# A change to a kernel

A Trainium2 kernel in raw Bass. Each change is traced through the code before it is run; then its result is given, and at the end why.

## The inputs

From the reference program:

~~~python
D_MODEL = 1024
BATCH = 1
SEQ = 1024
DEPTH = 1
DEC_BATCH = 8
DEC_SEQ = 8
PAST_LEN = 8192
PAGE_SIZE = 128
N_META = 16
H_R = 8
HD_R = 64
C_R = H_R * HD_R
D_W_LORA = 64
D_A_LORA = 64
D_G_LORA = 128
P_R = 3 * C_R + D_W_LORA + D_A_LORA + D_G_LORA
LNX_EPS = 64e-5
H_A = 8
H_KV = 4
HD_A = 64
C_A = H_A * HD_A
C_KV = H_KV * HD_A
H_IDX = 8
D_IDX = 64
TOPK_MAX = 256
P_A = C_A + 2 * C_KV + H_IDX * D_IDX + H_IDX + D_IDX
ROPE_THETA = 500000.0
ROT_FRAC = 4
Q_BLOCK = 128
P_G = 2 * D_MODEL
N_IN = P_R + P_A + P_G
D_FF = ((8 * D_MODEL // 3 + 127) // 128) * 128
CONV_W = 3
RMS_EPS = 1e-6
kernel_name = 'hybrid_rwkv7_dsa_step'
~~~

The reference program's inputs, by name, type and shape:

~~~text
x_prompt: float32 [1, 1024, 1024]
x_sample: float32 [8, 8, 1024]
cache_k: float32 [1, 640, 128, 4, 64]
cache_v: float32 [1, 640, 128, 4, 64]
cache_kidx: float32 [1, 640, 128, 64]
state_rwkv: float32 [1, 8, 8, 64, 64]
state_rwkv_shift: float32 [1, 8, 1792]
state_ffn_conv: float32 [1, 8, 2, 2816]
page_table: int32 [8, 64]
meta_tokens: float32 [16, 1024]
norm1_g: float32 [1, 1024]
w_in: float32 [1, 1024, 5448]
rwkv_mu: float32 [1, 1792]
rwkv_w0: float32 [1, 512]
rwkv_w_w2: float32 [1, 64, 512]
rwkv_a0: float32 [1, 512]
rwkv_w_a2: float32 [1, 64, 512]
rwkv_w_g2: float32 [1, 128, 512]
rwkv_k_k: float32 [1, 512]
rwkv_k_a: float32 [1, 512]
rwkv_r_k: float32 [1, 8, 64]
rwkv_lnx_g: float32 [1, 512]
rwkv_lnx_b: float32 [1, 512]
w_br_rwkv: float32 [1, 512, 1024]
w_br_attn: float32 [1, 512, 1024]
w_out: float32 [1, 1024, 1024]
norm2_g: float32 [1, 1024]
w_up: float32 [1, 1024, 5632]
conv_w: float32 [1, 3, 2816]
conv_b: float32 [1, 2816]
w_down: float32 [1, 2816, 1024]
final_norm_g: float32 [1024]
~~~

## The kernel

This version passes the check below. Parts that the changes do not touch are left out, as marked.

~~~python
import concourse.bass as bass
from concourse import mybir
from contextlib import ExitStack
F32 = mybir.dt.float32
I32 = mybir.dt.int32
U32 = mybir.dt.uint32
ALU = mybir.AluOpType
ACT = mybir.ActivationFunctionType
AX = mybir.AxisListType
D = 1024
KD = D // 128
N_META, SEQ = 16, 1024
TP = N_META + SEQ
NSEQ, QS = 8, 8
TS = NSEQ * QS
R = TP + TS
BLOCKS = [(r, min(128, R - r)) for r in range(0, R, 128)]
NB = len(BLOCKS)
EPS = 1e-6
HD = 64
P_R, P_A = 1792, 1608
CQ, CK, CQI, CKI, CV, CWI = 0, 512, 768, 1280, 1344, 1600
PAST, PAGE, NPAGES, NPOOL = 8192, 128, 64, 640
TOPK = 256
# ... lines 25 to 140 stand in the diff
                        pe.transpose(PT[:, 4 + j, 0:n], H[0:n, b % 2, CQI + 128 * j:CQI + 128 * j + 128],
                                     ident[0:n, 0:n])
                    for j in range(2):
# ... lines 144 to 168 stand in the diff
                    c, s = (cs[0:n, b, j:j + 1, :].to_broadcast([n, 21, 8]) for j in range(2))
                    dve.tensor_tensor(t[0:n, 0], x1, c, ALU.mult)
                    dve.tensor_tensor(t[0:n, 1], x2, s, ALU.mult)
                    dve.tensor_tensor(t[0:n, 2], x2, c, ALU.mult)
                    dve.tensor_tensor(t[0:n, 3], x1, s, ALU.mult)
                    dve.drain()
                    dve.tensor_tensor(x1, t[0:n, 0], t[0:n, 1], ALU.subtract)
# ... lines 176 to 188 stand in the diff
    QB = [(i, min(128, TP - 128 * i), min(128 * (i + 1), TP)) for i in (8, 7, 6, 5, 4, 3, 2, 1, 0)]
    chunks = lambda m: [(c, min(512, m - c)) for c in range(0, m, 512)]
    SEL = [j for j, (_, _, m) in enumerate(QB) if m > TOPK]
    NS = len(SEL)
    NT = P_R // 128
    NU = 3 * (NT + 2 * D // 128)
    with ExitStack() as sc:
        sc.enter_context(nc.cleanup_on_exit())
        def sb(name, shape, dt=F32):
            return sc.enter_context(nc.sbuf_tensor(f"dp_{name}", shape, dt))
        NR = 6
        RL = sb("RL", [128, NR, 512])
        SCORE = sb("SCORE", [128, sum(x for _, _, x in QB)])
        EQ, CUM, ones = (sb(n, [128, TP]) for n in ("EQ", "CUM", "ones"))
# ... lines 203 to 211 left out
        W = sb("W", [128, 2, KD, 256])
# ... lines 213 to 217 left out
        PS = sc.enter_context(nc.psum_tensor("dp_PS", [128, 8, 512], F32))
        PTB = [PS[:, x].rearrange("p (e n) -> p e n", e=4) for x in (4, 6)]
        PO = PS[:, 5]
        names = ("small_in", "later_in", "dotted", "rectified", "weighted", "scored", "peaked", "expd", "normed", "tiled",
                 "untiled", "summed", "placed", "zeroed", "padded", "turned",
# ... lines 223 to 230 stand in the diff
        NH = len(HEADS)
        size = lambda u: (QB[HEADS[u][0]][2], 128 if u == 0 else QB[HEADS[u][0]][1])
        pieces = lambda j: [(c, w, h) for c, w in chunks(QB[j][2]) for h in (range(8) if j else (None,))]
        ORDER = [SEL[1], SEL[0]] + SEL[2:]
        dots0 = {j: sum(len(pieces(x)) for x in ORDER[:ORDER.index(j)]) for j in SEL}
        first_col = [sum(x for _, _, x in QB[:j]) for j in range(NQ)]
# ... lines 237 to 248 left out
        bank = lambda f: PS[:, (4, 6)[f % 2]] if f < AHEAD else PS[:, 7]
# ... lines 250 to 256 left out
        with nc.Block() as block:
            @block.sync
            def _(sp):
                def load(p):
                    if p >= 2:
                        sp.wait_ge(product, 6 * (p - 1))
                    sp.dma_start(W[:, p % 2], I["w_rw"][:, p]).then_inc(w_in[p % 2], 16)
                def sends(u):
# ... lines 265 to 267 left out
                    if j == 2 and t >= NT:
                        sp.wait_ge(copied, u + 1)
                        sp.dma_start(gates[t - NT], PX[:, t % 2, 0:R]).then_inc(gate_out[t % 2], 16)
                    if j == 2 and t < NT:
                        sp.wait_ge(mixed, t + 1)
                        sp.dma_start(PM_dram[t], PMT[:, t % 2]).then_inc(pm_out[t % 2], 16)
                def send_rows(j):
                    i, n, m = QB[j]
# ... lines 276 to 288 stand in the diff
                                     allow_slow_non_contiguous=True).then_inc(early_in, 16)
                for v in range(AHEAD):
                    sends(v)
                for x, team in enumerate(teams):
# ... lines 293 to 296 left out
                        send_rows(j - 1)
                send_rows(NQ - 1)
                for i in range(2):
# ... lines 300 to 305 stand in the diff
            @block.tensor
            def _(pe):
                def unit(f, first=0, end=KD):
                    t, j = f // 3, f % 3
                    if first == 0 and f % 6 == 0:
                        pe.wait_ge(w_in[t // 2 % 2], 16 * (t // 4 + 1))
                    if first == 0 and f >= 2:
                        pe.wait_ge(copied, f - 1 if f < AHEAD else f)
# ... lines 314 to 319 left out
                def dot(j, p):
# ... lines 321 to 330 left out
                    pe.matmul(PS[0:n, dots % 4, 0:w], T["QIT"][a:a + HD, h // 2, 128 * i:128 * i + n],
                              T["KIT"][a:a + HD, c:c + w], start=True, stop=True).then_inc(dotted, 1)
                def gather(p):
                    c, w, _ = pieces(0)[p]
                    dots = dots0[0] + p
                    pe.wait_ge(rectified, dots + 1)
                    pe.wait_ge(turned, 2)
# ... lines 338 to 341 left out
                def scores(x):
                    team = teams[x]
                    j, first = HEADS[team[0]]
# ... lines 345 to 361 left out
                def tile_up(u):
                    m, n = size(u)
                    tiles = tile0[u]
                    pe.wait_ge(normed, u + 1)
                    for t, k in groups(m):
                        if tiles >= 2:
                            pe.wait_ge(untiled, tiles - 1)
# ... lines 369 to 372 left out
                        last.then_inc(tiled, 1)
                        tiles += 1
                def values(team):
                    j, first = HEADS[team[0]]
# ... lines 377 to 387 left out
                    last.then_inc(summed, len(team))
                def packed_values():
# ... lines 390 to 399 left out
                    last.then_inc(summed, 1)
                for d, (j, p) in enumerate(all_pieces):
                    if d == 4:
                        pe.wait_ge(padded, 1)
                        pe.transpose(PS[:, 5, 0:16], WD[:, :], ident[0:16, 0:16]).then_inc(turned, 1)
# ... lines 405 to 413 left out
                pe.wait_ge(copied, AHEAD)
# ... lines 415 to 435 left out
            def _(act):
                def evacuate(u):
# ... lines 438 to 441 left out
                    if j == 0:
                        if t >= 2:
                            act.wait_ge(mixed, min(t - 1, NT))
                        if t >= NT + 2:
                            act.wait_ge(gate_out[t % 2], 16 * ((t - NT) // 2))
                        if 2 <= t < NT:
                            act.wait_ge(pm_out[t % 2], 16 * (t // 2))
# ... lines 449 to 463 left out
                    act.drain().then_inc(copied, 1)
                def rectify(j, p):
# ... lines 466 to 473 left out
                    act.activation(RL[0:n, dots % NR, 0:w], PS[0:n, dots % 4, 0:w], ACT.Relu).then_inc(rectified, 1)
                def exponential(u):
                    m, n = size(u)
                    act.wait_ge(peaked, u + 1)
                    act.activation(P[0:n, u % 4, 0:m], P[0:n, u % 4, 0:m], ACT.Exp,
                                   bias=npeak[0:n, u % 4:u % 4 + 1], scale=HD ** -0.5,
                                   accum_out=den[0:n, u % 4:u % 4 + 1])
                    act.drain().then_inc(expd, 1)
                def untile(u):
                    m, n = size(u)
                    if u >= 2:
                        act.wait_ge(summed, u - 1)
                    for b, (t, k) in enumerate(groups(m)):
                        act.wait_ge(tiled, tile0[u] + b + 1)
# ... lines 488 to 495 left out
                def place(j):
                    i, n, m = QB[j]
                    act.wait_ge(summed, 8 * j + 1)
                    if j >= 2:
                        act.wait_ge(ya_out[j % 2], 16 * (j // 2))
# ... lines 501 to 527 left out
            def _(pool):
                for i in range(2):
                    pool.memset(PX[:, i, 0:1], 0.0)
                pool.drain().then_inc(zeroed, 1)
                for t in range(NT):
                    px, pm = PX[:, t % 2], PMT[:, t % 2]
                    seqs = px[:, 1 + TP:].rearrange("p (b q) -> p b q", q=9)
                    later_rows = pm[:, TP:R].rearrange("p (b q) -> p b q", q=8)
                    pool.wait_ge(copied, 3 * t + 3)
                    pool.tensor_tensor(pm[:, 0:TP], pm[:, 0:TP], px[:, 0:TP], ALU.add)
                    pool.tensor_tensor(later_rows, later_rows, seqs[:, :, 0:8], ALU.add)
                    pool.drain().then_inc(mixed, 1)
                pool.wait_ge(masked, 1)
                for h in range(8):
                    pool.dma_start(P[16 * h:16 * h + 16, 3, :], SCORE[0:16, 0:TP]).then_inc(spread, 16)
            @block.vector
            def _(dve):
# ... lines 545 to 550 left out
                def weigh(j, p):
# ... lines 552 to 558 left out
                    else:
                        dve.wait_ge(rectified, dots + 1)
                        rl, wi = RL[0:n, dots % NR, 0:w], T["WI"][0:n, i, h:h + 1]
# ... lines 562 to 573 left out
                def tally(values, op, result):
                    for x, j in enumerate(SEL):
                        i, n, m = QB[j]
                        dve.tensor_scalar(EQ[0:n, 0:m], scored_of(j), values(n, x), None, op, ALU.add,
                                          accum_out=result[0:n, x:x + 1])
# ... lines 579 to 633 left out
                        dve.tensor_copy(index[half, :, y, :], T["QIT"][half, :, 1024:TP])
# ... lines 635 to 639 left out
                def peak_of(u):
# ... lines 641 to 646 left out
                    dve.tensor_tensor_reduce(out=P[0:n, s, 0:m], in0=scores_of(u)[0:n, 0:m], in1=mask,
                                             scale=1.0, scalar=-3.4e38, op0=ALU.add, op1=ALU.max,
                                             accum_out=peak[0:n, s:s + 1])
# ... lines 650 to 694 left out
def sample_scores(nc, I, E, low, PM_dram, SC, ident):
    NR = 4 * 4
    with ExitStack() as sc:
# ... lines 698 to 702 left out
        KT = sb("KT", [128, 2, 64, 128])
        RL = sb("RL", [128, 8, 512])
# ... lines 705 to 710 left out
        PS = sc.enter_context(nc.psum_tensor("ss_PS", [128, 4, 512], F32))
        PW = sc.enter_context(nc.psum_tensor("ss_PW", [128, 2, 512], F32))
# ... lines 713 to 721 left out
            def _(sp):
                for dst, src in ((low["wa2"][0:64, :], I["w_w2"]), (low["wa2"][64:128, :], I["w_a2"]),
                                 (low["vec"][:, 0:4, :], I["rvec"][:, 0:4, :]), (low["vec"][:, 5, :], I["rvec"][:, 4, :]),
                                 (low["vec"][:, 6, :], I["lnb"])):
                    sp.dma_start(dst, src).then_inc(low_in, 16)
                sp.wait_ge(woven, 4)
                sp.dma_start(low["PML"][:, :, :], PM_dram.rearrange("t p n -> p t n")[:, 12:14]).then_inc(low_in, 16)
                sp.wait_ge(own_placed, 1)
                for p in range(4):
                    sp.dma_start(SC[64 + 16 * p:64 + 16 * p + 16, HALF - QS:HALF],
                                 SCQ[32 * p:32 * p + 16, :]).then_inc(own_sent, 16)
                for p in range(4):
                    sp.wait_ge(placed, 4 * p + 4)
                    for t in range(4):
                        rows = SCT[32 * t:32 * t + 16, p % 2].rearrange("p r n -> p (r n)")
                        early, late = SC[16 * p:16 * p + 16, :], SC[64 + 16 * p:64 + 16 * p + 16, :]
                        if t < 2:
                            sp.dma_start(early[:, 2048 * t:2048 * t + 2048], rows).then_inc(sent[p % 2], 16)
                        elif t == 2:
                            sp.dma_start(early[:, 4096:HALF], rows[:, 0:HALF - 4096]).then_inc(sent[p % 2], 16)
                            sp.dma_start(late[:, 0:6144 - HALF], rows[:, HALF - 4096:]).then_inc(sent[p % 2], 16)
                        else:
                            sp.dma_start(late[:, 6144 - HALF:PAST - HALF], rows).then_inc(sent[p % 2], 16)
                sp.wait_ge(own_sent, 64)
                for i in range(2):
                    sp.wait_ge(sent[i], 2 * 80)
            @block.gpsimd
            def _(pool):
                for b in range(NSEQ):
                    if b >= 2:
                        pool.wait_ge(woven, b - 1)
                    pool.indirect_dma_start(
                        out=KX[:, b % 2, :], out_offset=None, in_=I["cache_kidx"],
                        in_offset=bass.IndirectOffsetOnAxis(ap=E["idx"][:, b:b + 1], axis=0)
                    ).then_inc(kx_in[b % 2], 16)
            @block.scalar
            def _(act):
                def weave(p):
                    for s in range(2):
                        act.wait_ge(kx_in[s], 16 * (p + 1))
                        if p >= 2:
                            act.wait_ge(turned, 16 * (p - 1))
                        act.activation(KXI[:, p % 2, :, s, :], KX[:, s, :].rearrange("p (o d) -> p o d", d=HD),
                                       ACT.Copy).then_inc(woven, 1)
                act.wait_ge(own_dotted, 1)
                act.activation(RLQ[:, :, :], PS[:, 0, 0:4 * QS].rearrange("p (a q) -> p a q", a=4),
                               ACT.Relu).then_inc(own_rectified, 1)
                weave(0)
                weave(1)
                for c in range(4 * NR):
                    act.wait_ge(dotted, c // 2 + 1)
                    if c >= 8:
                        act.wait_ge(weighted, c // 4 - 1)
                    act.activation(RL[:, c % 8, :], PS[:, c % 4, :], ACT.Relu).then_inc(rectified, 1)
                    if c % 16 == 7 and c // 16 < 2:
                        weave(c // 16 + 2)
                act.wait_ge(low_in, 96)
                act.activation(low["PML"][0:64, 0, :], low["PML"][0:64, 0, :], ACT.Tanh)
                act.activation(low["PML"][:, 1, :], low["PML"][:, 1, :], ACT.Sigmoid)
# ... lines 781 to 795 left out
                def turn(g):
                    p = g // 16
                    if g % 16 == 0:
                        pe.wait_ge(woven, 2 * p + 2)
                    if g >= 2:
                        pe.wait_ge(evacuated, g - 1)
                    for o in range(4):
                        last = pe.transpose(PK[:, g % 2, o, :],
                                            KXI[:, p % 2, 4 * (g % 16) + o, :, :].rearrange("p s d -> p (s d)"), ident[:, :])
                    last.then_inc(turned, 1)
# ... lines 806 to 870 left out
def rwkv_factors(nc, I, PM_dram, PM, low, F, PL):
# ... lines 872 to 876 left out
    with ExitStack() as sc:
# ... lines 878 to 883 left out
        ones = sb("ones", [128, 128])
# ... lines 885 to 890 left out
        PW, PA, PG = (W0, W1), (A0, A1), (G0, G1)
# ... lines 892 to 899 left out
        with nc.Block() as block:
            @block.sync
            def _(sp):
                rows = PM_dram.rearrange("t p n -> p t n")
                for dst, src in ((keep[:, :], I["keep"]), (hsum[:, :, :], I["hsum32"]), (hback[:, :, :], I["hback32"]),
                                 (g2[:, :], I["w_g2"]), (ones[:, :], I["ones_pair"])):
                    sp.dma_start(dst, src).then_inc(small_in, 16)
                sp.dma_start(PM[:, 4:8], rows[:, 4:8]).then_inc(k_in, 16)
                sp.dma_start(PM[:, 0:4], rows[:, 0:4]).then_inc(r_in, 16)
                sp.dma_start(PM[:, 8:12], rows[:, 8:12]).then_inc(v_in, 16)
# ... lines 910 to 991 left out
            def _(dve):
# ... lines 993 to 1026 left out
                for u in range(NV):
                    j, c, cols, w = at(u)
                    A, B = F["A"][:, c, cols], F["B"][:, c, cols]
# ... lines 1030 to 1050 left out
def rwkv_chunks(nc, I, PM, F, PL, s_out, ss_out, yr_dram, ident):
    with ExitStack() as sc:
# ... lines 1053 to 1074 left out
        G0, G1, C0, C1 = (sc.enter_context(nc.psum_tensor(f"rc_P{i}", [128, 512], F32)) for i in range(4))
# ... lines 1076 to 1082 left out
        (small_in, started, padded, gram, g_dve, g_act, w1_done, w1_read, wt_read, u_done, u_read, y_done, y_read,
         s_done, s_read, spread, ss_done, ss_read, ss_new, sent, ss_in, mean_done, centred, squared, var_done, var_read,
         deviated, rooted, back_done, gated, yr_ready) = (nc.alloc_semaphore(name=f"rc_{n}") for n in names)
# ... lines 1086 to 1101 left out
        before = lambda c: sum(levels(x) for x in range(c % 2, c, 2))
# ... lines 1103 to 1117 left out
            def _(sp):
                for dst, src in ((masks[:, :, :], I["masks"]), (seqm[:, :], I["seqm"]),
                                 (lng[:, :], I["lng"]), (pairs[:, :], I["ones_pair"]),
                                 (hsum[:, :, :], I["hsum"]), (hback[:, :, :], I["hback"])):
                    sp.dma_start(dst, src).then_inc(small_in, 16)
                sp.dma_start(SS[:, :, :, :], I["state"]).then_inc(ss_in, 16)
                sp.wait_ge(ss_new, 4)
                sp.dma_start(ss_out, SS[:, :, :, :]).then_inc(sent, 16)
                for b in range(LASTB):
                    c, w = YC[b]
                    sp.wait_ge(yr_ready, b + 1)
                    sp.dma_start(yr_dram[:, :, c:c + w], F["G"][:, :, c:c + w]).then_inc(sent, 16)
                sp.wait_ge(s_read, 17)
                sp.dma_start(s_out, ST[:, :, :]).then_inc(sent, 16)
                c, w = YC[LASTB]
                sp.wait_ge(yr_ready, LASTB + 1)
                sp.dma_start(yr_dram[:, :, c:c + w], F["G"][:, :, c:c + w]).then_inc(sent, 16)
                sp.wait_ge(sent, 16 * 7)
            @block.gpsimd
            def _(pool):
                pool.memset(ST[:, :], 0.0)
                pool.drain().then_inc(started, 1)
                pool.memset(XP[:, :], 0.0)
                pool.drain()
                r, w = row0(SHORT), width(SHORT)
                for i, src in enumerate((PM[:, 0:4], PM[:, 12:16], F["B"], PM[:, 4:8], PM[:, 8:12])):
                    pool.tensor_copy(XP[:, i, :, 0:w], src[:, :, r:r + w])
                pool.drain().then_inc(padded, 1)
# ... lines 1146 to 1556 left out
def tail(nc, I, S, SC_dram, gates, yr_dram, ya_dram, v_out, conv_out, y, ident):
    W = 368
    PW = TP - 2 * W
    HALF_F = NF // 2
    with ExitStack() as sc:
# ... lines 1562 to 1580 left out
        T = sb("T", [128, 2, 3, W + 2])
# ... lines 1582 to 1591 left out
        ones = sb("ones", [128, 128])
# ... lines 1593 to 1629 left out
        wm_in, g_in, xr_in, wu_in, wd_in, kv_in, y_out = (
            [nc.alloc_semaphore(name=f"tl_{n}{i}") for i in range(k)]
            for n, k in (("wm_in", 2), ("g_in", 4), ("xr_in", 2), ("wu_in", 2), ("wd_in", 3), ("kv_in", 4),
                         ("y_out", 2)))
# ... lines 1634 to 1641 left out
        use = {k: n for n, k in enumerate(order)}
        bank = lambda *k: RB[use[k] % 3]
# ... lines 1644 to 1647 left out
        with nc.Block() as block:
# ... lines 1649 to 1923 left out
            def _(act):
                def square(i):
                    n, t = i // KD, i % KD
                    if n < BY_PE and i >= 2:
                        act.wait_ge(sq_used, i - 1)
                    if n >= BY_PE and t == 0:
                        act.wait_ge(sq_used, sq_before(n))
                    if n >= BY_PE and t >= 3:
                        act.wait_ge(totalled, (LAST - 1) * (n - BY_PE) + t - 2)
                    act.wait_ge(x1_done, i + 1)
                    to = TOTAL[:, :] if n >= BY_PE and t == 0 else SQ[:, t % 2, :]
                    act.activation(to, X1[:, t, :], ACT.Square).then_inc(squared, 1)
                def root(n):
# ... lines 1937 to 1939 left out
                    act.activation(RS[:, :], PSUM_S[:, 0:W], ACT.Sqrt, bias=eps[:, 0:1],
                                   scale=1.0 / D).then_inc(rooted, 1)
# ... lines 1942 to 1993 left out
                def slot(s):
# ... lines 1995 to 2001 left out
                    if s >= 2 and s % 2 == 0 and s < 34:
# ... lines 2003 to 2006 left out
                        act.activation(P[:, h % 2, :], PSS[:, 0:NK], ACT.Exp, bias=st[:, h % 2, 1:2],
                                       scale=HD ** -0.5, accum_out=st[:, h % 2, 2:3])
# ... lines 2009 to 2053 left out
            def _(pool):
# ... lines 2055 to 2086 left out
            def _(dve):
# ... lines 2088 to 2136 left out
                def scale(n):
                    dve.wait_ge(rooted, n + 1)
                    dve.reciprocal(RS[:, :], RS[:, :])
                    dve.drain()
                    if n and n % 2 == 0:
                        dve.wait_ge(turned, 3 * n)
# ... lines 2143 to 2145 left out
                def lists():
# ... lines 2147 to 2160 left out
                    dve.wait_ge(spread, 32)
# ... lines 2162 to 2207 left out
                def slot(s):
# ... lines 2209 to 2226 left out
                    if s >= 4 and s % 2 == 0:
                        h = (s - 4) // 2
                        dve.wait_ge(summed, h + 1)
# ... lines 2230 to 2241 left out
                for g in range(3):
# ... lines 2243 to 2274 left out
                    if g >= 1:
                        first = BY_POOL if g == 1 else 0
# ... lines 2277 to 2302 left out
def program(nc, I, O, stop=99):
    ctx = ExitStack()
    with ctx:
        def sb(name, shape, dt=F32):
            return ctx.enter_context(nc.sbuf_tensor(name, shape, dt))
        def scratch(name, shape):
            return nc.dram_tensor(name, shape, F32).ap()
        ident = sb("ident", [128, 128])
        S = {"qT": scratch("qT", (128, 4, TS)), "kT": scratch("kT", (128, 2, TS)),
             "wi": scratch("wi", (TS, 8))}
        PM_dram = scratch("PM_dram", (P_R // 128, 128, R))
# ... lines 2314 to 2320 stand in the diff
            E = {"QB": se("QB", [128, 4, 64]), "KQ": se("KQ", [128, TS]), "wcol": se("wcol", [128, 4]),
                 "sel": se("sel", [128, 2, 32]), "pt": se("pt", [128, 8], I32), "half": se("half", [128, 1]),
                 "idx": se("idx", [128, 8], I32)}
            with ExitStack() as hold:
                def sh(name, shape):
                    return hold.enter_context(nc.sbuf_tensor(name, shape, F32))
# ... lines 2327 to 2339 stand in the diff
            with ExitStack() as hold:
                def sr(name, shape):
                    return hold.enter_context(nc.sbuf_tensor(name, shape, F32))
                early = sr("early", [128, 3 * 4 * R])
                F = {n: early[:, 4 * R * i:4 * R * i + 4 * R].rearrange("p (c r) -> p c r", c=4)
                     for i, n in enumerate(("B", "G", "RKK"))}
                PM = sr("PM", [128, 16, R])
                F["A"] = PM[:, 12:16]
                PL = sr("PL", [128, 4, 25])
# ... lines 2349 to 2362 stand in the diff
    half = HD // 8
    inv = f(500000.0) ** (-np.arange(half, dtype=f) / half)
    pos = np.concatenate([np.arange(TP), np.tile(PAST + np.arange(QS), NSEQ)]).astype(f)
    angle = pos[:, None] * inv.astype(f)[None, :]
    def by_block(a):
        out = np.zeros((NB * 128, half), f)
        out[:R] = a
        return out.reshape(NB, 128, half).transpose(1, 0, 2)
# ... lines 2371 to 2400 left out
def laid_out(a):
# ... lines 2402 to 2404 left out
    tiled = lambda w: w.reshape(-1, 128, w.shape[1]).transpose(1, 0, 2)
    dsa = a["w_in"][0][:, P_R:P_R + P_A]
    q = dsa[:, 0:512].reshape(D, 2, 2, 2, HD).transpose(0, 1, 3, 2, 4).reshape(D, 512)
    dsa = np.concatenate([q, dsa[:, 512:768], dsa[:, 1024:1536], dsa[:, 1544:1608], dsa[:, 768:1024],
                          dsa[:, 1536:1544]], 1)
    tiles = lambda w: w.reshape(-1, 128, w.shape[1] // 128, 128).transpose(1, 2, 0, 3)
    attn = a["w_br_attn"][0].reshape(2, 2, 2, HD, D).transpose(0, 2, 1, 3, 4).reshape(512, D)
    wb = np.stack([tiles(a["w_br_rwkv"][0]), tiles(attn)], 2)
    wu = np.stack([tiles(a["w_up"][0][:, :DFF]), tiles(a["w_up"][0][:, DFF:])], 3)
    x = np.concatenate([a["meta_tokens"], a["x_prompt"][0], a["x_sample"].reshape(TS, D)])
    vecs = [a[n][0].reshape(-1) for n in ("rwkv_w0", "rwkv_a0", "rwkv_k_k", "rwkv_k_a", "rwkv_r_k")]
    return {
        "x": x,
# ... lines 2418 to 2424 stand in the diff
        "cache_kidx": a["cache_kidx"].reshape(NPOOL * 2, PAGE // 2 * HD),
        "cache_kv": np.concatenate([a[n].reshape(NPOOL * PAGE, 256) for n in ("cache_k", "cache_v")], 1),
        "pt_half": pt[:, np.arange(128) // 2].T, "pt_query": np.repeat(pt, QS, 0),
        "mu": col(a["rwkv_mu"][0], 14),
        "shift": a["state_rwkv_shift"][0].reshape(NSEQ, 14, 128).transpose(2, 1, 0),
        "rvec": np.stack([col(v, 4) for v in vecs], 1),
        "lng": col(a["rwkv_lnx_g"][0], 4), "lnb": col(a["rwkv_lnx_b"][0], 4),
        "state": a["state_rwkv"][0].reshape(NSEQ, 4, 2, 64, 64).transpose(2, 4, 1, 0, 3).reshape(128, 4, NSEQ, 64),
# ... lines 2433 to 2435 left out
_OUTS = {"y": (R, D), "k": (R, 256), "v": (R, 256), "ki": (R, 64), "shift": (128, 14, 1 + NSEQ),
         "state_p": (128, 4, 64), "state_s": (128, 4, NSEQ, 64), "conv": (128, NF, 1 + NSEQ, 2)}
def kernel(**inputs):
# ... lines 2439 to 2451 left out
    y, k, v, ki, shift, sp, ss, conv = (np.asarray(got[f"out_{n}"]) for n in _OUTS)
    shift = shift.transpose(2, 1, 0).reshape(1 + NSEQ, P_R)
    sp = sp.reshape(2, 64, 4, 64).transpose(2, 0, 3, 1).reshape(1, 1, 8, 64, 64)
    ss = ss.reshape(2, 64, 4, NSEQ, 64).transpose(3, 2, 0, 4, 1).reshape(1, NSEQ, 8, 64, 64)
# ... lines 2456 to 2464 left out
~~~

## The check

Each version is built for the chip and then run in the instruction-level simulator with its race detector on. The run must end, and the outputs must be finite and agree with the reference within bounds. A version can fail by a data race, a semaphore race, a deadlock, NaN or inf, wrong values, a read of memory that it has not written, or a refusal by the build. The simulator fills memory that was never written with NaN and refuses most reads of bytes that still belong to an earlier tile.

## Change 1, to the kernel above

~~~diff
--- before.py
+++ after.py
@@ -25,116 +25,89 @@
 BIG = 1e30
 LOW, TAKEN = -3.0e38, -3.3e38
 DFF = 2816
-def norm(nc, ctx, K, tag, x, gain, xT, ident, ahead=()):
+def project_attention(nc, I, xT, ident, T, k_out, v_out, ki_out, S):
+    NC4 = P_A // 4
+    HALF_K = KD // 2
+    PIECES = [(0, 128), (128, 512), (512, R)]
     with ExitStack() as sc:
         sc.enter_context(nc.cleanup_on_exit())
-        X = sc.enter_context(nc.sbuf_tensor(f"{tag}_X", [128, 3, D], F32))
-        junk = sc.enter_context(nc.sbuf_tensor(f"{tag}_junk", [128, D], F32))
-        ss = sc.enter_context(nc.sbuf_tensor(f"{tag}_ss", [128, NB], F32))
-        mhalf = sc.enter_context(nc.sbuf_tensor(f"{tag}_mhalf", [128, 1], F32))
-        rs = sc.enter_context(nc.sbuf_tensor(f"{tag}_rs", [128, NB], F32))
-        g = sc.enter_context(nc.sbuf_tensor(f"{tag}_g", [128, KD], F32))
-        PS = sc.enter_context(nc.psum_tensor(f"{tag}_PS", [128, 2, KD, 128], F32))
-        loaded = [nc.alloc_semaphore(name=f"{tag}_loaded{i}") for i in range(3)]
-        g_in, summed, rooted, scaled, turned, stored = (
-            nc.alloc_semaphore(name=f"{tag}_{n}")
-            for n in ("g_in", "summed", "rooted", "scaled", "turned", "stored"))
+        W = sc.enter_context(nc.sbuf_tensor("pa_W", [128, 4, KD, NC4], F32))
+        X = sc.enter_context(nc.sbuf_tensor("pa_X", [128, 3, D], F32))
+        junk = sc.enter_context(nc.sbuf_tensor("pa_junk", [128, D], F32))
+        ss = sc.enter_context(nc.sbuf_tensor("pa_ss", [128, NB], F32))
+        rs = sc.enter_context(nc.sbuf_tensor("pa_rs", [128, NB], F32))
+        mhalf = sc.enter_context(nc.sbuf_tensor("pa_mhalf", [128, 1], F32))
+        ones = sc.enter_context(nc.sbuf_tensor("pa_ones", [128, 128], F32))
+        diag = sc.enter_context(nc.sbuf_tensor("pa_diag", [128, 2, 128], F32))
+        g = sc.enter_context(nc.sbuf_tensor("pa_g", [128, KD], F32))
+        H = sc.enter_context(nc.sbuf_tensor("pa_H", [128, 2, P_A], F32))
+        KID = sc.enter_context(nc.sbuf_tensor("pa_KID", [128, 2, 128], F32))
+        cs = sc.enter_context(nc.sbuf_tensor("pa_cs", [128, NB, 2, 8], F32))
+        t = sc.enter_context(nc.sbuf_tensor("pa_t", [128, 4, 21, 8], F32))
+        PG = sc.enter_context(nc.psum_tensor("pa_PG", [128, 4, 512], F32))
+        PT = sc.enter_context(nc.psum_tensor("pa_PT", [128, 12, 128], F32))
+        PR = sc.enter_context(nc.psum_tensor("pa_PR", [128, 512], F32))
+        written, loaded, w_in, x_in = (
+            [nc.alloc_semaphore(name=f"pa_{n}{i}") for i in range(k)]
+            for n, k in (("written", 2), ("loaded", 3), ("w_in", 5), ("x_in", 3)))
+        (g_in, ident_in, cs_in, gained, summed, rooted, gemm_done, copied, roped, turned, stored, spread) = (
+            nc.alloc_semaphore(name=f"pa_{n}")
+            for n in ("g_in", "ident_in", "cs_in", "gained", "summed", "rooted", "gemm_done", "copied", "roped",
+                      "turned", "stored", "spread"))
         with nc.Block() as block:
             @block.sync
             def _(sp):
-                sp.dma_start(g[:, :], gain.rearrange("(k p) -> p k", p=128),
+                def load_rows(b):
+                    r, n = BLOCKS[b]
+                    sp.dma_start(X[0:n, b % 3, :], I["x"][r:r + n, :]).then_inc(loaded[b % 3], 16)
+                def load_turned(i):
+                    lo, hi = PIECES[i]
+                    sp.dma_start(xT[:, :, lo:hi], I["xt"][:, :, lo:hi]).then_inc(x_in[i], 16)
+                sp.dma_start(g[:, :], I["norm1_g"].rearrange("(k p) -> p k", p=128),
                              allow_slow_non_contiguous=True).then_inc(g_in, 16)
+                load_turned(0)
+                for i in range(2):
+                    ks = slice(HALF_K * i, HALF_K * i + HALF_K)
+                    sp.dma_start(W[:, 0, ks, :], I["w_dsa"][:, 0, ks, :]).then_inc(w_in[i], 16)
+                load_rows(0)
+                sp.dma_start(W[:, 1], I["w_dsa"][:, 1]).then_inc(w_in[2], 16)
+                sp.dma_start(W[:, 2], I["w_dsa"][:, 2]).then_inc(w_in[3], 16)
+                load_rows(1)
+                sp.dma_start(W[:, 3], I["w_dsa"][:, 3]).then_inc(w_in[4], 16)
+                load_turned(1)
+                for j, c in enumerate((I["cos"], I["sin"])):
+                    sp.dma_start(cs[:, :, j, :], c).then_inc(cs_in, 16)
+                sp.dma_start(ident[:, :], I["ident"]).then_inc(ident_in, 16)
+                load_rows(2)
+                load_turned(2)
                 for b, (r, n) in enumerate(BLOCKS):
-                    if b >= 3:
-                        sp.wait_ge(turned, b - 2)
-                    sp.dma_start(X[0:n, b % 3, :], x[r:r + n, :]).then_inc(loaded[b % 3], 16)
-                    if 2 <= b and ahead:
-                        dst, src, arrived = ahead[b - 2]
-                        sp.dma_start(dst, src).then_inc(arrived, 16)
-                for dst, src, arrived in ahead[NB - 2:]:
-                    sp.dma_start(dst, src).then_inc(arrived, 16)
-            @block.scalar
-            def _(act):
-                for b, (r, n) in enumerate(BLOCKS):
-                    act.wait_ge(loaded[b % 3], 16 * (b // 3 + 1))
-                    act.activation(junk[0:n, :], X[0:n, b % 3, :], ACT.Square,
-                                   accum_out=ss[0:n, b:b + 1]).then_inc(summed, 1)
-                    act.drain()
+                    if b + 3 < NB:
+                        sp.wait_ge(summed, b + 1)
+                        load_rows(b + 3)
+                    sp.wait_ge(roped, b + 1)
+                    for dst, c, w in ((k_out, CK, 256), (v_out, CV, 256), (ki_out, CKI, 64)):
+                        sp.dma_start(dst[r:r + n, :], H[0:n, b % 2, c:c + w]).then_inc(written[b % 2], 16)
+                for i in range(2):
+                    sp.wait_ge(written[i], 48 * ((NB + 1 - i) // 2))
             @block.gpsimd
             def _(pool):
                 pool.memset(mhalf[:, :], -0.5)
+                pool.memset(ones[:, :], 1.0)
                 for b, (r, n) in enumerate(BLOCKS):
                     pool.wait_ge(summed, b + 1)
                     pool.tensor_scalar(rs[0:n, b:b + 1], ss[0:n, b:b + 1], 1.0 / D, EPS, ALU.mult, ALU.add)
                     pool.drain()
                     pool.tensor_tensor(rs[0:n, b:b + 1], rs[0:n, b:b + 1], mhalf[0:n, :],
                                        ALU.pow).then_inc(rooted, 1)
-            @block.vector
-            def _(dve):
-                dve.wait_ge(g_in, 16)
-                for b, (r, n) in enumerate(BLOCKS):
-                    dve.wait_ge(rooted, b + 1)
-                    dve.tensor_scalar(X[0:n, b % 3, :], X[0:n, b % 3, :], rs[0:n, b:b + 1], None,
-                                      ALU.mult).then_inc(scaled, 1)
-                    dve.wait_ge(turned, b + 1)
-                    dve.tensor_tensor(xT[:, :, r:r + n], PS[:, b % 2, :, 0:n],
-                                      g[:, :].rearrange("p (k a) -> p k a", a=1).to_broadcast([128, KD, n]),
-                                      ALU.mult).then_inc(stored, 1)
             @block.tensor
             def _(pe):
-                for b, (r, n) in enumerate(BLOCKS):
-                    pe.wait_ge(scaled, b + 1)
-                    if b >= 2:
-                        pe.wait_ge(stored, b - 1)
-                    for k in range(KD):
-                        last = pe.transpose(PS[:, b % 2, k, 0:n], X[0:n, b % 3, 128 * k:128 * k + 128],
-                                            ident[0:n, 0:n])
-                    last.then_inc(turned, 1)
-def dsa_project(nc, W, w_loaded, cos, sin, xT, ident, T, k_out, v_out, ki_out, S):
-    NC4 = P_A // 4
-    with ExitStack() as sc:
-        sc.enter_context(nc.cleanup_on_exit())
-        H = sc.enter_context(nc.sbuf_tensor("pa_H", [128, 2, P_A], F32))
-        KID = sc.enter_context(nc.sbuf_tensor("pa_KID", [128, 2, 128], F32))
-        cs = sc.enter_context(nc.sbuf_tensor("pa_cs", [128, NB, 2, 8], F32))
-        t = sc.enter_context(nc.sbuf_tensor("pa_t", [128, 4, 21, 8], F32))
-        PG = sc.enter_context(nc.psum_tensor("pa_PG", [128, 4, 512], F32))
-        PT = sc.enter_context(nc.psum_tensor("pa_PT", [128, 12, 128], F32))
-        written = [nc.alloc_semaphore(name=f"pa_written{i}") for i in range(2)]
-        cs_in, gemm_done, copied, roped, turned, stored, spilled = (
-            nc.alloc_semaphore(name=f"pa_{n}")
-            for n in ("cs_in", "gemm_done", "copied", "roped", "turned", "stored", "spilled"))
-        with nc.Block() as block:
-            @block.sync
-            def _(sp):
-                for j, c in enumerate((cos, sin)):
-                    sp.dma_start(cs[:, :, j, :], c).then_inc(cs_in, 16)
-                for b, (r, n) in enumerate(BLOCKS):
-                    sp.wait_ge(roped, b + 1)
-                    for dst, c, w in ((k_out, CK, 256), (v_out, CV, 256), (ki_out, CKI, 64)):
-                        sp.dma_start(dst[r:r + n, :], H[0:n, b % 2, c:c + w]).then_inc(written[b % 2], 16)
-                for i in range(2):
-                    sp.wait_ge(written[i], 48 * ((NB + 1 - i) // 2))
-                sp.wait_ge(stored, NB)
-                sp.dma_start(S["qT"], T["QT"][:, :, TP:R]).then_inc(spilled, 16)
-                sp.dma_start(S["kT"], T["KT"][:, :, TP:R]).then_inc(spilled, 16)
-                sp.dma_start(S["wi"], T["WI"][TP % 128:TP % 128 + TS, NB - 1, :]).then_inc(spilled, 16)
-                sp.wait_ge(spilled, 48)
-            @block.tensor
-            def _(pe):
-                for b, (r, n) in enumerate(BLOCKS):
-                    if b >= 1:
-                        pe.wait_ge(copied, 4 * b)
-                    for c in range(4):
-                        for k in range(KD):
-                            if b == 0 and c == 0:
-                                pe.wait_ge(w_loaded[k], 16)
-                            last = pe.matmul(PG[0:n, c, 0:NC4], xT[:, k, r:r + n],
-                                             W[:, k, NC4 * c:NC4 * c + NC4], start=k == 0, stop=k == KD - 1)
-                        last.then_inc(gemm_done, 1)
+                def turn(b):
+                    r, n = BLOCKS[b]
                     pe.wait_ge(roped, b + 1)
                     if b >= 1:
                         pe.wait_ge(stored, b)
+                    else:
+                        pe.wait_ge(ident_in, 16)
                     for j in range(4):
                         pe.transpose(PT[:, j, 0:n], H[0:n, b % 2, CQ + 128 * j:CQ + 128 * j + 128],
                                      ident[0:n, 0:n])
@@ -144,25 +117,65 @@
                         pe.transpose(PT[:, 8 + j, 0:n], H[0:n, b % 2, CK + 128 * j:CK + 128 * j + 128],
                                      ident[0:n, 0:n])
                     pe.transpose(PT[:, 10, 0:n], KID[0:n, b % 2, :], ident[0:n, 0:n]).then_inc(turned, 1)
+                    pe.matmul(PR[:, 0:n], ones[0:n, :], diag[0:n, b % 2, 0:n], start=True,
+                              stop=True).then_inc(spread, 1)
+                for b, (r, n) in enumerate(BLOCKS):
+                    for c in range(4):
+                        if b >= 1:
+                            pe.wait_ge(copied, 4 * (b - 1) + c + 1)
+                        if b == 0 and c:
+                            pe.wait_ge(w_in[c + 1], 16)
+                        for k in range(KD):
+                            if b == 0 and c == 0 and k % HALF_K == 0:
+                                pe.wait_ge(w_in[k // HALF_K], 16)
+                                pe.wait_ge(gained, k // HALF_K + 1)
+                            if c == 0 and k == 0 and r in (PIECES[1][0], PIECES[2][0]):
+                                pe.wait_ge(gained, 3 if r == PIECES[1][0] else 4)
+                            last = pe.matmul(PG[0:n, c, 0:NC4], xT[:, k, r:r + n], W[:, c, k, :],
+                                             start=k == 0, stop=k == KD - 1)
+                        last.then_inc(gemm_done, 1)
+                        if c == 0 and b >= 1:
+                            turn(b - 1)
+                turn(NB - 1)
             @block.scalar
             def _(act):
+                def square(b):
+                    r, n = BLOCKS[b]
+                    act.wait_ge(loaded[b % 3], 16 * (b // 3 + 1))
+                    act.activation(junk[0:n, :], X[0:n, b % 3, :], ACT.Square,
+                                   accum_out=ss[0:n, b:b + 1]).then_inc(summed, 1)
+                    act.drain()
+                def store(b):
+                    r, n = BLOCKS[b]
+                    act.wait_ge(turned, b + 1)
+                    act.activation(T["QT"][:, :, r:r + n], PT[:, 0:4, 0:n], ACT.Copy)
+                    act.activation(T["QIT"][:, :, r:r + n], PT[:, 4:8, 0:n], ACT.Copy)
+                    act.activation(T["KT"][:, :, r:r + n], PT[:, 8:10, 0:n], ACT.Copy)
+                    act.activation(T["KIT"][:, r:r + n], PT[:, 10, 0:n], ACT.Copy).then_inc(stored, 1)
+                square(0)
                 for b, (r, n) in enumerate(BLOCKS):
+                    act.wait_ge(rooted, b + 1)
                     if b >= 2:
                         act.wait_ge(turned, b - 1)
                         act.wait_ge(written[b % 2], 48 * (b // 2))
                     for c in range(4):
                         act.wait_ge(gemm_done, 4 * b + c + 1)
                         act.activation(H[0:n, b % 2, NC4 * c:NC4 * c + NC4], PG[0:n, c, 0:NC4],
-                                       ACT.Copy).then_inc(copied, 1)
-                    act.wait_ge(turned, b + 1)
-                    act.activation(T["QT"][:, :, r:r + n], PT[:, 0:4, 0:n], ACT.Copy)
-                    act.activation(T["QIT"][:, :, r:r + n], PT[:, 4:8, 0:n], ACT.Copy)
-                    act.activation(T["KT"][:, :, r:r + n], PT[:, 8:10, 0:n], ACT.Copy)
-                    act.activation(T["KIT"][:, r:r + n], PT[:, 10, 0:n], ACT.Copy).then_inc(stored, 1)
+                                       ACT.Copy, scale=rs[0:n, b:b + 1]).then_inc(copied, 1)
+                        if c == 0 and b >= 1:
+                            store(b - 1)
+                        if c == 1 and b + 1 < NB:
+                            square(b + 1)
+                store(NB - 1)
             @block.vector
             def _(dve):
-                dve.wait_ge(cs_in, 32)
-                for b, (r, n) in enumerate(BLOCKS):
+                def gain(i, k, n):
+                    lo, hi = PIECES[i]
+                    x = xT[:, k:k + n, lo:hi]
+                    dve.tensor_tensor(x, x, g[:, k:k + n].rearrange("p (k a) -> p k a", a=1).to_broadcast(
+                        [128, n, hi - lo]), ALU.mult).then_inc(gained, 1)
+                def rope(b):
+                    r, n = BLOCKS[b]
                     dve.wait_ge(copied, 4 * b + 4)
                     heads = H[0:n, b % 2, 0:CV].rearrange("p (h d) -> p h d", d=HD)
                     x1, x2 = heads[:, :, 0:8], heads[:, :, 8:16]
@@ -176,13 +189,37 @@
                     dve.tensor_tensor(x2, t[0:n, 2], t[0:n, 3], ALU.add)
                     dve.drain()
                     if b >= 2:
-                        dve.wait_ge(turned, b - 1)
+                        dve.wait_ge(spread, b - 1)
                     for j in range(2):
                         dve.tensor_copy(KID[0:n, b % 2, HD * j:HD * j + HD], H[0:n, b % 2, CKI:CKI + HD])
+                    dve.tensor_scalar(diag[0:n, b % 2, 0:n], ident[0:n, 0:n], rs[0:n, b:b + 1], None, ALU.mult)
                     dve.tensor_copy(T["V"][0:n, b, :], H[0:n, b % 2, CV:CV + 256])
                     dve.tensor_scalar(T["WI"][0:n, b, :], H[0:n, b % 2, CWI:CWI + 8], 8 ** -0.5 * HD ** -0.5,
-                                      None, ALU.mult).then_inc(roped, 1)
-                    dve.drain()
+                                      None, ALU.mult)
+                    dve.drain().then_inc(roped, 1)
+                def level(b):
+                    r, n = BLOCKS[b]
+                    dve.wait_ge(spread, b + 1)
+                    x = xT[:, :, r:r + n]
+                    dve.tensor_tensor(x, x, PR[:, 0:n].rearrange("p (a n) -> p a n", a=1).to_broadcast([128, KD, n]),
+                                      ALU.mult)
+                    dve.drain()
+                dve.wait_ge(g_in, 16)
+                dve.wait_ge(x_in[0], 16)
+                gain(0, 0, HALF_K)
+                gain(0, HALF_K, HALF_K)
+                dve.wait_ge(x_in[1], 16)
+                gain(1, 0, KD)
+                dve.wait_ge(cs_in, 32)
+                dve.wait_ge(ident_in, 16)
+                for b in range(NB):
+                    rope(b)
+                    if b == 0:
+                        dve.wait_ge(x_in[2], 16)
+                        gain(2, 0, KD)
+                    if b:
+                        level(b - 1)
+                level(NB - 1)
 CH = 64
 COLS = [(0, 368), (368, 368), (736, 368)]
 def prompt_and_project(nc, I, S, E, T, xT, ya_dram, PM_dram, shift_out, gates, ident):
@@ -223,8 +260,9 @@
                  "gathered", "masked", "spread", "early_in", "indexed", "product", "copied", "mixed", "sent")
         (small_in, later_in, dotted, rectified, weighted, scored, peaked, expd, normed, tiled, untiled, summed, placed,
          zeroed, padded, turned, gathered, masked, spread, early_in, indexed, product, copied, mixed, sent) = (nc.alloc_semaphore(name=f"dp_{n}") for n in names)
-        w_in, gate_out, pm_out, ya_out = (
-            [nc.alloc_semaphore(name=f"dp_{n}{i}") for i in range(2)] for n in ("w_in", "gate_out", "pm_out", "ya_out"))
+        w_in, gate_out, pm_out, ya_out, spilled = (
+            [nc.alloc_semaphore(name=f"dp_{n}{i}") for i in range(2)]
+            for n in ("w_in", "gate_out", "pm_out", "ya_out", "spilled"))
         groups = lambda m: [(t, min(4, -(-m // 128) - t)) for t in range(0, -(-m // 128), 4)]
         NQ = len(QB)
         HEADS = [(0, None)] + [(j, h) for j in range(1, NQ) for h in range(8)]
@@ -276,13 +314,17 @@
                     sp.wait_ge(placed, j + 1)
                     sp.dma_start(ya_dram[:, :, 128 * i:128 * i + n], YB[:, j % 2, :, 0:n]).then_inc(ya_out[j % 2], 16)
                 load(0)
+                sp.dma_start(S["wi"], T["WI"][TP % 128:TP % 128 + TS, NB - 1, :]).then_inc(spilled[0], 16)
                 sp.dma_start(later[:, :], I["later"]).then_inc(later_in, 16)
                 sp.dma_start(mu[:, :], I["mu"]).then_inc(small_in, 16)
                 sp.dma_start(sh[:, :, :], I["shift"]).then_inc(small_in, 16)
                 load(1)
                 for dst, src in ((E["pt"], I["pt_half"]), (E["half"], I["half"]), (E["sel"], I["sel"])):
                     sp.dma_start(dst[...], src).then_inc(early_in, 16)
+                for name, tile in (("qT", T["QT"]), ("kT", T["KT"])):
+                    sp.dma_start(S[name], tile[:, :, TP:R]).then_inc(spilled[1], 16)
                 wi = S["wi"].rearrange("(p s q) h -> s h q p", s=2, q=8)
+                sp.wait_ge(spilled[0], 16)
                 for s in range(2):
                     for h in range(8):
                         sp.dma_start(E["wcol"][64 * s + 8 * h:64 * s + 8 * h + 8, :], wi[s, h],
@@ -300,6 +342,7 @@
                     sp.wait_ge(gate_out[i], 16 * 8)
                     sp.wait_ge(pm_out[i], 16 * 7)
                     sp.wait_ge(ya_out[i], 16 * ((NQ + 1 - i) // 2))
+                sp.wait_ge(spilled[1], 32)
                 sp.dma_start(shift_out, SH[:, :, :]).then_inc(sent, 16)
                 sp.wait_ge(sent, 16)
                 sp.wait_ge(indexed, 1)
@@ -2314,7 +2357,6 @@
         yr_dram, ya_dram = scratch("yr_dram", (128, 4, R)), scratch("ya_dram", (128, 4, TP))
         SC = scratch("SC_dram", (128, HALF))
         gates = scratch("gates", (2 * D // 128, 128, R))
-        copy(nc, I["ident"], ident[:, :], "ident_in")
         with ExitStack() as soon:
             def se(name, shape, dt=F32):
                 return soon.enter_context(nc.sbuf_tensor(name, shape, dt))
@@ -2327,13 +2369,7 @@
                 T = {"QT": sh("QT", [128, 4, R]), "QIT": sh("QIT", [128, 4, R]), "KT": sh("KT", [128, 2, R]),
                      "KIT": sh("KIT", [128, R]), "V": sh("V", [128, NB, 256]), "WI": sh("WI", [128, NB, 8])}
                 xT = sh("xT", [128, KD, R])
-                with ExitStack() as first:
-                    W = first.enter_context(nc.sbuf_tensor("pa_W", [128, KD, P_A], F32))
-                    w_loaded = [nc.alloc_semaphore(name=f"pa_w_loaded{k}") for k in range(KD)]
-                    norm(nc, first, KD, "n1", I["x"], I["norm1_g"], xT, ident,
-                         [(W[:, k, :], I["w_dsa"][:, k, :], w_loaded[k]) for k in range(KD)])
-                    dsa_project(nc, W, w_loaded, I["cos"], I["sin"], xT, ident, T,
-                                O["k"], O["v"], O["ki"], S)
+                project_attention(nc, I, xT, ident, T, O["k"], O["v"], O["ki"], S)
                 prompt_and_project(nc, I, S, E, T, xT, ya_dram, PM_dram, O["shift"], gates, ident)
             low = {"PML": se("PML", [128, 2, R]), "wa2": se("wa2", [128, 512]), "vec": se("vec", [128, 7, 4])}
             sample_scores(nc, I, E, low, PM_dram, SC, ident)
@@ -2349,14 +2385,6 @@
                 rwkv_factors(nc, I, PM_dram, PM, low, F, PL)
                 rwkv_chunks(nc, I, PM, F, PL, O["state_p"], O["state_s"], yr_dram, ident)
         tail(nc, I, S, SC, gates, yr_dram, ya_dram, O["v"], O["conv"], O["y"], ident)
-def copy(nc, t, o, name):
-    with nc.cleanup_on_exit():
-        d = nc.alloc_semaphore(name=name)
-        with nc.Block() as block:
-            @block.sync
-            def _(sp):
-                sp.dma_start(o, t).then_inc(d, 16)
-                sp.wait_ge(d, 16)
 def shape_constants():
     import numpy as np
     f = np.float32
@@ -2418,7 +2446,7 @@
         "norm1_g": a["norm1_g"][0], "gains": np.stack([col(a["norm2_g"][0], 8), col(a["final_norm_g"], 8)], 1),
         "w_rw": np.concatenate([tiled(a["w_in"][0][:, c:c + 256])[:, None] for c in
                                 [256 * p for p in range(7)] + [P_R + P_A + 256 * p for p in range(8)]], 1),
-        "w_dsa": tiled(dsa), "wb": wb.reshape(128, 8, 1024), "wo": tiles(a["w_out"][0]).reshape(128, 8, 1024),
+        "w_dsa": tiled(dsa).reshape(128, 8, 4, P_A // 4).transpose(0, 2, 1, 3), "wb": wb.reshape(128, 8, 1024), "wo": tiles(a["w_out"][0]).reshape(128, 8, 1024),
         "wu": wu.reshape(128, NF, 2048), "wd": tiles(a["w_down"][0]).reshape(128, 8, NF * 128),
         "xt": tiled(x.T),
         "w_w2": a["rwkv_w_w2"][0], "w_a2": a["rwkv_w_a2"][0], "w_g2": a["rwkv_w_g2"][0],
~~~

### Trace

1. The hunks in order.
 - `norm` and `dsa_project` become `project_attention`. SBUF: `W` [128,4,8,402], `X`, `junk`, `ss`, `rs`, `mhalf`, `ones`, `diag`, `g`, `H`, `KID`, `cs`, `t`. PSUM: `PG`, `PT`, `PR`. New semaphores include `x_in`, `gained`, `spread`, `ident_in`.
 - Sync queue: loads `xt` pieces, weights, rows, cos/sin and ident, then output stores.
 - Tensor queue: `turn(b)` now comes one block late and ends with a `PR` matmul.
 - Scalar queue: `square`, `store`, and copies with `scale=rs`.
 - Vector queue: `gain`, `rope`, `level`.
 - `prompt_and_project`: the three spills move in, with `spilled[0]` and `spilled[1]`.
 - `program`: the ident copy and helper `copy` go; `w_dsa` is re-laid.

2. Space. PSUM: `PG` is 4 banks, `PT` is 12*128 fp32 = 3 banks, `PR` 1 bank, total 8. SBUF: `W` 51,456 B, the rest about 35 KB, `T` 58,080 B, `xT` 35,328 B, about 180 KB with small tiles, against about 208 KiB usable. It fits.

3. Weights and layout. `reshape(128, 8, 4, P_A // 4).transpose(0, 2, 1, 3)` gives [128,4,8,402], matching `W[:, c, k, :]`. Chunk 0 waits `w_in[0]` and `w_in[1]`; chunks 1 to 3 wait `w_in[c + 1]`, indices 2, 3, 4, which the three later loads increment. Each is a separate semaphore with one 16. Closed.

4. Are the `xT` bytes scaled by `g` before the matmuls read them? `gain` increments `gained` to 1 and 2 (piece 0 halves), 3 (128:512), 4 (512:1104). PE waits 1 and 2 at k=0 and 4, 3 at r=128, and 4 at r=512. Each `gain` follows its `x_in`. Closed.

5. Rows and `rs`. `load_rows(b + 3)` overwrites slot b%3 after `summed` >= b+1, and `square(b)` is the only reader of `X`. The Pool engine turns `ss` into `rs` with a drain between its two operations. Scalar waits `rooted` >= b+1 before using `scale=rs[0:n, b:b + 1]`. Vector reads `rs` for `diag` after `copied` >= 4b+4, which follows that Scalar wait. `ones` is set by the Pool engine before the drain that precedes the first `rooted`; PE reaches it through `roped`. Ordered.

6. Reuse of `H`, `KID`, `diag`. For b=2 Scalar waits `turned` >= 1 and `written[0]` >= 48, so block 0's transposes and stores are over. Vector's reads of `H` end at the drain incrementing `roped`, which precedes `turned`. `rope(2)` waits `spread` >= 1 before writing `KID` and `diag` slot 0. That matmul follows the transposes on PE, and the Trainium skill's TensorE page says matmuls complete in program order. Closed.

7. Can the queues block each other? Trip b=1: PE does chunk 0 after `copied` >= 1, then `turn(0)` waits `roped` >= 1, which needs `copied` >= 4, all from block 0. Scalar copies chunk 0, then `store(0)` waits `turned` >= 1. Vector `rope(1)` waits `copied` >= 8, reached after PE does chunks 1 to 3. `square(2)` needs only a row load issued up front; `square(3)` needs `load_rows(3)`, issued after `summed` >= 1. At the end, `turn(8)` waits `roped` >= 9 and `stored` >= 8, then `store(8)` and `level(8)` follow. No cycle.

8. `PT` and `PG`. `turn(b)` waits `stored` >= b before overwriting what `store(b-1)` read. Chunk c of block b waits `copied` >= 4(b-1)+c+1, exactly the copy of that bank. Both have a return path from reader to writer.

9. Does `PR` have a return path too? There is one buffer: `PR[:, 0:n]`, with no slot index. Writer: `pe.matmul(PR[:, 0:n], ones[0:n, :], diag[0:n, b % 2, 0:n], ...).then_inc(spread, 1)`. Reader: `level(b)`, after `dve.wait_ge(spread, b + 1)`. The forward direction is ordered. The reverse needs `turn(b+1)` to wait for the end of `level(b)`.

10. Trip by hand. Vector runs `rope(0)`, `gain(2, 0, KD)`, `rope(1)`, `level(0)`, `rope(2)`, `level(1)`. `turn(1)` waits `roped` >= 2 and `stored` >= 1. `roped` becomes 2 at the final drain of `rope(1)`, which stands before `level(0)` on the Vector queue. `stored` >= 1 comes from Scalar's `store(0)`. So once `rope(1)` ends, PE may run 11 transposes and the `PR` matmul while Vector is still reading `PR` for an [128, 8, 128] multiply.

11. Could another wait close it? Before `turn(1)`, PE does block 2 chunk 0, waiting `copied` >= 5, a Scalar count. Scalar waits on `rooted`, `turned`, `written`, `gemm_done` and `loaded`. `written` follows `roped`, never `level`. `level` ends in a plain `dve.drain()` with no increment. The next Vector increment after `level(0)` is `roped` = 3 from `rope(2)`, which `turn(2)` awaits, one trip too late. The middle trip repeats it: `turn(5)` needs `roped` >= 6 from `rope(5)`, while `level(4)` is issued after it. At the last trip `turn(8)` needs `roped` 9, before `level(7)`. The read of `PR` by `level(b-1)` and the write by `turn(b)` stay unordered on every trip. The PSUM page also names a TensorE write and a VectorE read on one bank and quadrant at once as a collision.

12. Remaining places. `level(b)` rewrites `xT` block b after `spread` >= b+1, later than PE's reads of that block. Ident: PE's first use waits `ident_in` in `turn(0)`, and Vector waits it before `rope(0)`. The spills read `T` after the previous Block; the `wcol` loads wait `spilled[0]` >= 16, and `spilled[1]` >= 32 closes qT and kT.

13. Weighing. Buffers, counts and layouts hold, and no deadlock appears. The single `PR` bank is rewritten with no wait on its reader, so nothing orders the matmul of block b after `level(b-1)`. Timing might keep them apart, but a race detector goes by ordering. The forecast is a data race on `PR`, first between `turn(1)` and `level(0)`.

Verdict before the run: it fails with a data race (chance of passing: 4 in 100).

### Result

The version failed with a data race.

~~~text
PsumBankConflict: PSUM bank conflict (core 0): PE WRITE(pa_PR) and the earlier DVE READ(pa_PR) both use PSUM bank 7, partitions 0-31, and nothing orders them: the earlier instruction is DVE instruction #27 and engine PE is only synchronized with DVE instructions through #26.
Prior Instruction I-826 : DVE TensorTensor wait:S[pa_spread]>=1 out=[dt.float32@xT_set:[[8832, 128], [1104, 8], [1, 128]]] in=[dt.float32@xT_set:[[8832, 128], [1104, 8], [1, 128]], dt.float32@pa_PR_set:[[512, 128], [0, 8], [1, 128]]] op=AluOpType.mult 
Current Instruction I-271 :  PE Matmult out=[dt.float32@pa_PR_set:[[512, 128], [1, 128]]] in=[dt.float32@pa_diag_set+128:[[256, 128], [1, 128]], dt.float32@pa_ones_set:[[128, 128], [1, 128]]] start_tensor_calc=True stop_tensor_calc=True tile_size=(128, 128) tile_position=(0, 0)  update:S[pa_spread]++1
~~~

## Trying a fix

Step 11 of the trace found this fault. The prior DVE read I-826 is `level(0)`, waiting `pa_spread` >= 1; the PE write I-271 with `pa_diag_set+128` is `turn(1)`. PSUM bank 7 is `PR`. The repair must make `turn(b)` wait for `level(b-1)`; other printed buffers have that return path.

~~~diff
--- before.py
+++ after.py
@@ -51,8 +51,8 @@
             [nc.alloc_semaphore(name=f"pa_{n}{i}") for i in range(k)]
             for n, k in (("written", 2), ("loaded", 3), ("w_in", 5), ("x_in", 3)))
-        (g_in, ident_in, cs_in, gained, summed, rooted, gemm_done, copied, roped, turned, stored, spread) = (
+        (g_in, ident_in, cs_in, gained, summed, rooted, gemm_done, copied, roped, turned, stored, spread, levelled) = (
             nc.alloc_semaphore(name=f"pa_{n}")
             for n in ("g_in", "ident_in", "cs_in", "gained", "summed", "rooted", "gemm_done", "copied", "roped",
-                      "turned", "stored", "spread"))
+                      "turned", "stored", "spread", "levelled"))
         with nc.Block() as block:
             @block.sync
@@ -118,4 +118,6 @@
                                      ident[0:n, 0:n])
                     pe.transpose(PT[:, 10, 0:n], KID[0:n, b % 2, :], ident[0:n, 0:n]).then_inc(turned, 1)
+                    if b >= 1:
+                        pe.wait_ge(levelled, b)
                     pe.matmul(PR[:, 0:n], ones[0:n, :], diag[0:n, b % 2, 0:n], start=True,
                               stop=True).then_inc(spread, 1)
@@ -204,5 +206,5 @@
                     dve.tensor_tensor(x, x, PR[:, 0:n].rearrange("p (a n) -> p a n", a=1).to_broadcast([128, KD, n]),
                                       ALU.mult)
-                    dve.drain()
+                    dve.drain().then_inc(levelled, 1)
                 dve.wait_ge(g_in, 16)
                 dve.wait_ge(x_in[0], 16)
~~~

`levelled` reaches b only when `level(b-1)` has drained, and `turn(b)` waits for that before it rewrites `PR`. No cycle arises: `level(b-1)` stands directly after `rope(b)`, which `turn(b)` already awaits, and needs only `spread` >= b from `turn(b-1)`. The cost is one more semaphore and no memory. The remaining risk is a second fault that the first one hid, in the moved spills or in left-out lines; the printed waits there look complete. Chance of passing: 88 in 100.

The patched version passed the check.

The run confirms that the new wait orders `level(b-1)` before the `PR` matmul of `turn(b)` without a deadlock, and that no second fault shows in the simulator; the patched version was not run on a chip. The patch cures the fault. It gives up the overlap of that matmul, and of the PE work queued behind it, with the Vector engine's multiply. The rest of the change stays, and the printed code shows no other place to mend.

## Why change 1 failed

The deciding rule is the one in the message: a PE write and an earlier DVE read that use one PSUM bank and quadrant, with nothing that orders them, are a bank conflict. The Trainium skill's PSUM page gives the harm on the chip: a TensorE write and a VectorE access to one bank and quadrant at once raise `PSUM_COLLISION`, and colliding reads return wrong data. A run on the chip is therefore at fault whenever the two overlap; whether they would, given the 11 transposes between, is not run. Before the change there was no `PR`, and in `norm` the wait on `stored` kept the transposes off a `PS` slot still being read.

The trace in hindsight. Steps 9 to 11 decided it and hold, and step 10 names the very pair in the message. Recounted: 11 transposes (4+4+2+1), `copied` >= 5 before block 2 chunk 0, `roped` >= 6 for `turn(5)` and 9 for `turn(8)`, 8 PSUM banks, 58,080 B for `T`. Step 11's list of waits agrees with the code: no Scalar or Sync count that PE awaits before the matmul of `turn(b)` follows `level(b-1)`, though later counts do follow earlier `level` calls through `roped`. The pass of the patched version leaves the closures of steps 3 to 8 and 12 unrefuted in the simulator. Step 12's order of the spills behind the earlier Block rests on what a Block does at its end, which the printed kernel lines do not show.

To carry over. When a change adds a buffer that one engine rewrites and another reads trip after trip, look for the wait that carries the reader's completion back to the next write of the same slot or PSUM bank. An increment that stands before the read on the reader's queue, such as `roped` here, does not serve.
